# A change to a kernel

A Trainium2 kernel in raw Bass. Each change is traced through the code before it is run; then its result is given, and at the end why.

## The inputs

From the reference program:

~~~python
D_MODEL = 1024
BATCH = 1
SEQ = 1024
DEPTH = 1
HEAD_DIM = 64
N_HEADS = 8
N_KV_HEADS = 2
GQA_GROUP = N_HEADS // N_KV_HEADS
WINDOW = 128
BLOCK = 128
ROT_DIM = HEAD_DIM // 4
ROPE_THETA = 500000.0
ATTN_WIDTH = N_HEADS * HEAD_DIM
KV_WIDTH = N_KV_HEADS * HEAD_DIM
CHUNK = 128
G_GROUPS = 8
G_GROUP_DIM = 64
G_WIDTH = G_GROUPS * G_GROUP_DIM
Q_END = ATTN_WIDTH
K_END = Q_END + KV_WIDTH
V_END = K_END + KV_WIDTH
Z_END = V_END + 2 * G_WIDTH
GA_END = Z_END + D_MODEL
IN_COLS = GA_END + D_MODEL
N_GROUPS = 4
EXPERTS_PER_GROUP = 8
N_EXPERTS = N_GROUPS * EXPERTS_PER_GROUP
TOP_K = 2
D_EXPERT = 512
EPS = 1e-5
NEG_INF = -1e30
kernel_name = "hybrid_swa_sink_chunked_gmlp_hier_moe"
_drawn_inputs = setup_inputs
def setup_inputs(seed: int = 0) -> dict:
    key = jax.random.key(seed)
    ks = jax.random.split(key, 24)
    n = lambda k, shape, scale: jax.random.normal(k, shape, jnp.float32) * scale
    return {
        "x": n(ks[0], (BATCH, SEQ, D_MODEL), 1.0),
        "norm1_g": 1.0 + n(ks[1], (DEPTH, D_MODEL), 0.05),
        "w_in": n(ks[2], (DEPTH, D_MODEL, IN_COLS), D_MODEL ** -0.5),
        "attn_sinks": n(ks[3], (DEPTH, N_HEADS), 1.0),
        "gmlp_ln_g": 1.0 + n(ks[4], (DEPTH, G_WIDTH), 0.05),
        "gmlp_ln_b": n(ks[5], (DEPTH, G_WIDTH), 0.05),
        "gmlp_ws": n(ks[6], (DEPTH, G_GROUPS, CHUNK, CHUNK), CHUNK ** -0.5),
        "gmlp_bs": 1.0 + n(ks[7], (DEPTH, G_GROUPS, CHUNK), 0.1),
        "w_attn_branch": n(ks[8], (DEPTH, ATTN_WIDTH, D_MODEL), ATTN_WIDTH ** -0.5),
        "w_gmlp_branch": n(ks[9], (DEPTH, G_WIDTH, D_MODEL), G_WIDTH ** -0.5),
        "w_out": n(ks[10], (DEPTH, D_MODEL, D_MODEL), D_MODEL ** -0.5),
        "norm2_g": 1.0 + n(ks[11], (DEPTH, D_MODEL), 0.05),
        "router_group_w": n(ks[12], (DEPTH, D_MODEL, N_GROUPS), D_MODEL ** -0.5),
        "router_group_b": n(ks[13], (DEPTH, N_GROUPS), 0.01),
        "router_expert_w": n(ks[14], (DEPTH, D_MODEL, N_EXPERTS), D_MODEL ** -0.5),
        "router_expert_b": n(ks[15], (DEPTH, N_EXPERTS), 0.01),
        "expert_w_gate": n(ks[16], (DEPTH, N_EXPERTS, D_MODEL, D_EXPERT), D_MODEL ** -0.5),
        "expert_w_up": n(ks[17], (DEPTH, N_EXPERTS, D_MODEL, D_EXPERT), D_MODEL ** -0.5),
        "expert_w_down": n(ks[18], (DEPTH, N_EXPERTS, D_EXPERT, D_MODEL), D_EXPERT ** -0.5),
        "final_norm_g": 1.0 + n(ks[19], (D_MODEL,), 0.05),
    }
def setup_inputs(seed=0):
    import zlib
    import numpy as np
    out = dict(_drawn_inputs(seed))
    spreads = {}
    factors = {'attn_sinks': 6.922, 'router_group_b': 5.232, 'router_expert_b': 4.779}
    for name, (base, spread) in spreads.items():
        noise = np.random.default_rng([zlib.crc32(name.encode()), seed]).standard_normal(out[name].shape)
        drawn = base * np.exp(spread * noise) if base else spread * noise
        out[name] = __import__('jax').numpy.asarray(drawn.astype(out[name].dtype))
    for name, factor in factors.items():
        out[name] = (out[name] * factor).astype(out[name].dtype)
    return out
~~~

## The kernel

This version passes the check below. Parts that the changes do not touch are left out, as marked.

~~~python
from contextlib import ExitStack
import numpy as np
import concourse.bass as bass
from concourse import mybir
F32 = mybir.dt.float32
F32R = mybir.dt.float32r
BF16 = mybir.dt.bfloat16
I32 = mybir.dt.int32
ACT = mybir.ActivationFunctionType
ALU = mybir.AluOpType
AX_X = mybir.AxisListType.X
P = 128
SEQ = 1024
D = 1024
KT = D // P
TILES = SEQ // P
HEADS, KV_HEADS, HD = 8, 2, 64
PAIRS = HEADS // KV_HEADS
ROT = HD // 4
QKV = HEADS * HD + 2 * KV_HEADS * HD
GW = 512
GROUPS = 8
# ... lines 23 to 28 left out
NE = N_GRP * PER_GRP
F = 512
EPS = 1e-5
NEG = -1e30
# ... lines 33 to 38 stand in the diff
SLAB_A, SLAB_B, SLAB_C0, SLAB_C1, SLAB_E0, SLAB_E1, SLAB_O, SLAB_X = 0, 3, 7, 10, 13, 16, 19, 23
SLAB_TAIL = SLAB_X + 6 * NE - 2
SLAB_OVER = SLAB_TAIL + 2
C_ID, C_IOTA, C_TRI, C_COS, C_SIN = 0, 128, 256, 384, 512
C_REV32, C_REV4, C_IOTA32, C_P, C_TILE, C_J = 640, 672, 676, 708, 709, 717
C_END = C_J + MAX_OVER + 1
# ... lines 45 to 65 left out
    before = np.where(p[:, None] < p[None], 0, NEG)
# ... lines 67 to 72 left out
def wait(eng, sem, count):
    if type(count) is int and count <= 0:
        return
    eng.wait_ge(sem, count)
def wait_apart(eng, sem, count, carrier, more=()):
    apart = type(count) is not int
    if apart:
        eng.drain()
    for s, c in [(sem, count), *more]:
# ... lines 82 to 88 stand in the diff
    body(0, 1, False, False)
    for work in between[1:]:
        work()
# ... lines 92 to 97 stand in the diff
          w_gmlp_branch, w_out, norm2_g, router_group_w, router_group_b, router_expert_w,
          router_expert_b, expert_w_gate, expert_w_up, expert_w_down, final_norm_g, consts, masks,
          out, debug):
    def scratch(name, cols):
        if name in debug:
            return debug[name]
        return nc.dram_tensor(name, (SEQ, cols), F32, kind="Internal").ap()
    qkv_d = scratch("qkv_d", QKV)
    z_d = scratch("z_d", 2 * GW)
    ao_d = scratch("ao_d", HEADS * HD)
    g_d = scratch("g_d", GW)
    am_d = scratch("am_d", D)
    mixed_d = scratch("mixed_d", D)
    h2_d = scratch("h2_d", D)
    acc_d = scratch("acc_d", D)
    x_rows = x[0]
    out_rows = out[0]
# ... lines 115 to 118 left out
    slabs = [win[:, 0:4, 0:HALF], win[:, 4:8, 0:HALF], win[:, :, HALF:QKV]]
# ... lines 120 to 130 left out
    with ExitStack() as ctx:
# ... lines 132 to 135 left out
        def sem(name):
            return ctx.enter_context(nc.semaphore(name))
        raw = sb("raw", [P, RAW_SLOTS, SLAB])
# ... lines 139 to 145 left out
        arena = sb("arena", [P, 6144])
        con = sb("con", [P, C_END])
# ... lines 148 to 151 left out
        wsT = sb("wsT", [P, GROUPS, P])
# ... lines 153 to 155 left out
        g1 = sb("g1", [P, KT])
# ... lines 157 to 163 left out
        mhalf = sb("mhalf", [P, 1])
        epsc = sb("epsc", [P, 1])
        scrap = sb("scrap", [P, 1])
        scrap_a = sb("scrap_a", [P, 1])
        meansq = sb("meansq", [P, 2])
        rstd = sb("rstd", [P, TILES])
        hrstd = sb("hrstd", [P, TILES])
        rstd2 = sb("rstd2", [P, 2])
        lnst = sb("lnst", [P, 6])
        lnmv = sb("lnmv", [P, 2, 2])
        lnrs = sb("lnrs", [P, 2])
        ident = con[:, C_ID:C_ID + P]
        pX = ps("pX", [P, 2, HALF])
        pA = [ps("pA0", [P, 2, HALF]), ps("pA1", [P, 2, HALF])]
        p6 = ps("p6", [P, HALF])
        p7 = ps("p7", [P, HALF])
        def area(base, at, *shape):
            n = int(np.prod(shape))
            v = base[:, at:at + n]
            if len(shape) == 1:
                return v
            names = "abc"[:len(shape)]
            return v.rearrange(f"p ({' '.join(names)}) -> p {' '.join(names)}", **dict(zip(names, shape)))
        a_x = area(arena, 0, 2, D)
        a_junk = area(arena, 2048, 512).bitcast(BF16)
        a_rot = area(arena, 2560, 2, 160)
        a_qkv = area(arena, 2880, 2, QKV)
        m_in = area(arena, 4416, M_END)
        b_qT = area(arena, 0, PAIRS, P)
        b_kT = area(arena, 512, KV_HEADS, 2 * P)
# ... lines 194 to 226 stand in the diff
        e_grow = sb("e_grow", [P, 1], I32)
# ... lines 228 to 233 left out
        o_sel = sb("o_sel", [P, NE])
# ... lines 235 to 242 stand in the diff
            "x_turned", "xgt_done", "sq_done", "eps_done", "rstd_done"))
        tile_done, act_evac, dve_evac, rope_done = (sem(n) for n in ("tile_done", "act_evac", "dve_evac", "rope_done"))
        qkv_out = [sem("qkv_out0"), sem("qkv_out1")]
        qkv_in = [sem("qkv_in0"), sem("qkv_in1")]
        qk_turned, qT_done, kT_done, s_done, nmax_done, exp_done, p_turned, pT_done, pv_done, o_done = (sem(n) for n in (
            "qk_turned", "qT_done", "kT_done", "s_done", "nmax_done", "exp_done", "p_turned", "pT_done", "pv_done", "o_done"))
        sink_arg, sink_exp, zv_done, hrstd_done = sem("sink_arg"), sem("sink_exp"), sem("zv_done"), sem("hrstd_done")
        z_out = [sem("z_out0"), sem("z_out1")]
        ao_out = [sem("ao_out0"), sem("ao_out1")]
        src_in = [sem("src_in0"), sem("src_in1")]
        z_in = [sem("z_in0"), sem("z_in1")]
        am_in = [sem("am_in0"), sem("am_in1")]
        g_out = [sem("g_out0"), sem("g_out1")]
        gate_out = [sem("gate_out0"), sem("gate_out1")]
        src_turned, hi_src, lo_src = (sem(n) for n in ("src_turned", "hi_src", "lo_src"))
# ... lines 258 to 264 stand in the diff
        r_dve, r_act, r_pe, route_done = sem("r_dve"), sem("r_act"), sem("r_pe"), sem("route_done")
        pos_copied, hot_done, tab_done, tab_read, row_copied, xs_in, xs_turned, hi_xs, lo_xs = (sem(n) for n in (
            "pos_copied", "hot_done", "tab_done", "tab_read", "row_copied", "xs_in", "xs_turned", "hi_xs", "lo_xs"))
# ... lines 268 to 275 stand in the diff
        def expert_slab(e, j):
            if type(e) is int and e == 0:
                return SLAB_X + j, 0
            if type(e) is int and e == NE:
                return SLAB_TAIL + j - 4, 0
            return SLAB_X - 2 + j, e
        def over_slab(item, j):
            return SLAB_OVER + j, item
        def freed(base, times=0):
# ... lines 285 to 295 left out
        def rows(t):
            return bass.ds(t * P, P)
        def split_hi(act, base, times=0):
# ... lines 299 to 301 left out
        def split_lo(dve, base, times=0):
# ... lines 303 to 307 left out
        def slab_ready(pe, base, times=0):
# ... lines 309 to 319 left out
        def _(sp):
            def load(src, base, times=0):
                wait(sp, hi_conv, base + times * 6 - RAW_SLOTS + 1)
                wait(sp, lo_conv, base + times * 6 - RAW_SLOTS + 1)
                dst = raw[:, base % RAW_SLOTS, :].rearrange("p (k n) -> p k n", n=src.shape[-1])
                sp.dma_start(dst, src).then_inc(raw_in[base % RAW_SLOTS], 16)
# ... lines 326 to 341 stand in the diff
            n_over = sp.value_load(over_n[0:1, 0:1], min_val=0, max_val=MAX_OVER)
            with sp.Fori(0, MAX_OVER) as item:
                with sp.If(n_over > item):
                    e = sp.value_load(over_ei[0:1, bass.ds(item, 1)], min_val=0, max_val=NE - 1)
# ... lines 346 to 360 stand in the diff
            pool.dma_start(bs[:], gmlp_bs).then_inc(small_in, 16)
            pool.dma_start(sinks[:], attn_sinks.broadcast_to([P, HEADS])).then_inc(small_in, 16)
            pool.dma_start(router_w[:, :, 0:N_GRP], router_group_w[0].rearrange("(k p) n -> p k n", p=P)).then_inc(small_in, 16)
# ... lines 364 to 366 left out
            def inverse_root(src, eps_sem, eps_count, dst, done):
                nc.gpsimd.tensor_tensor(src, src, epsc[:], ALU.add).then_inc(eps_sem, 1)
                wait(pool, eps_sem, eps_count)
                nc.gpsimd.tensor_tensor(dst, src, mhalf[:], ALU.pow).then_inc(done, 1)
            def stage_a(pair, u, first, last):
# ... lines 372 to 479 stand in the diff
                nc.gpsimd.tensor_copy(e_pos[:], pos[:, bass.ds(m, 1), :].rearrange("p a i -> p (a i)")).then_inc(pos_copied, 1)
                wait_apart(pool, pos_copied, m + 1, carry)
# ... lines 482 to 522 left out
            with pool.Fori(0, MAX_OVER) as item:
                with pool.If(n_over > item):
                    one_hot(item + NE, [(over_pos, item + 1)])
                    gather(item + NE)
# ... lines 527 to 551 stand in the diff
                nc.scalar.activation(sth[:, 4 * h:4 * h + 4, :], xgt[:, 4 * h:4 * h + 4, rows(t_next)], ACT.Copy).then_inc(hi_half, 1)
            def square_a(t, u, pair):
                wait(act, x_in[u], 16 * pair + 16)
                wait(act, rstd_done, t - 1)
                wait(act, sq_done, t)
                nc.scalar.activation(a_junk, a_x[:, u, :], ACT.Square, scale=D ** -0.5,
                                     accum_out=meansq[:, u:u + 1]).then_inc(sq_done, 1)
# ... lines 559 to 565 left out
            def stage_a(pair, u, first, last):
                t = 2 * pair + u
                if not last:
                    square_a(t + 1, 1 - u, pair + u)
                    wait(act, xgt_done, t + 2)
                for h in range(2):
                    stage_half(0, 0 if last else t + 1, half_no(0, t + 1, h), h)
                wait(act, half_free, half_no(0, t, 1) + 1)
                wait(act, rstd_done, t + 1)
                wait(act, qkv_out[u], 16 * pair)
                scale = rstd[:, bass.ds(t, 1)]
                nc.scalar.activation(a_qkv[:, u, 0:512].rearrange("p (j m d) -> p m j d", m=2, d=HD),
                                     pA[u][:, 0, :].rearrange("p (m j d) -> p m j d", m=2, d=HD), ACT.Copy, scale=scale)
                nc.scalar.activation(a_qkv[:, u, 512:QKV], pA[u][:, 1, 0:256], ACT.Copy, scale=scale).then_inc(act_evac, 1)
# ... lines 580 to 613 left out
            for c_stage in range(4):
                gmlp = c_stage == 0
                base = 8 * c_stage
                half_stage = 2 + c_stage
                if gmlp:
# ... lines 619 to 625 stand in the diff
                    t = 2 * pair + u
                    wait(act, src_turned, base + t + 1)
                    nc.scalar.copy(bth[:, :, :].rearrange("p k t -> p (k t)"), pX[:, 0, :]).then_inc(hi_src, 1)
                    if gmlp and not last:
                        gelu(t + 1, 1 - u, pair + u)
                    if not (last and c_stage == 3):
                        for h in range(2):
                            stage_half(half_stage, 0 if last else t + 1, half_no(half_stage, t + 1, h), h)
                    wait(act, half_free, half_no(half_stage, t, 1) + 1)
# ... lines 635 to 642 stand in the diff
            def stage_mix(t, h):
                wait(act, mix_turned, 2 * t + h + 1)
# ... lines 645 to 654 left out
            def stage_o(pair, u, first, last):
                t = 2 * pair + u
                if not last:
                    stage_mix(t + 1, 0)
                if not first:
                    h2T(t - 1)
                if not last:
                    stage_mix(t + 1, 1)
                wait(act, x2_done, t + 1)
                wait(act, rstd2_done, t - 1)
                wait(act, sq2_done, t)
                nc.scalar.activation(junk, o_x2, ACT.Square, scale=D ** -0.5, accum_out=meansq[:, u:u + 1]).then_inc(sq2_done, 1)
# ... lines 667 to 721 left out
            with act.Fori(0, MAX_OVER) as item:
                with act.If(n_over > item):
                    stage_xs(item + NE, item)
                    for j in range(6):
                        split_hi(act, *over_slab(item, j))
# ... lines 727 to 739 stand in the diff
            V.memset(epsc[:], EPS)
            V.memset(mhalf[:], -0.5).then_inc(mh_set, 1)
# ... lines 742 to 746 left out
            def x_to_sbuf(t):
                wait(dve, x_turned, t + 1)
                V.tensor_tensor(xgt[:, :, rows(t)], pX[:, :, :].rearrange("p a (k t) -> p (a k) t", t=P),
                                g1[:].unsqueeze(2).broadcast_to([P, KT, P]), ALU.mult).then_inc(xgt_done, 1)
            def stage_half(t_next, n, h):
                wait(dve, hi_half, n + 1)
# ... lines 753 to 759 stand in the diff
# ... lines 760 to 770 left out
            def stage_a(pair, u, first, last):
                t = 2 * pair + u
                if not last:
                    x_to_sbuf(t + 1)
                    wait(dve, xgt_done, t + 2)
                for h in range(2):
                    stage_half(0 if last else t + 1, half_no(0, t + 1, h), h)
                wait(dve, act_evac, t + 1)
                heads = a_qkv[:, u, 0:640].rearrange("p (h d) -> p h d", d=HD)
                prod = a_rot[:, 0, :].rearrange("p (h d) -> p h d", d=ROT)
# ... lines 781 to 786 stand in the diff
                dve.drain()
                V.tensor_tensor(heads[:, :, 0:ROT], prod, turn, ALU.add).then_inc(rope_done, 1)
# ... lines 789 to 794 left out
            def stage_b(pair, u, first, last):
# ... lines 796 to 803 left out
                def maxima(j):
# ... lines 805 to 808 left out
                    V.scalar_tensor_tensor(out=nmax[:, 2 * j:2 * j + 2], in0=nmax[:, 2 * j:2 * j + 2], scalar=-(HD ** -0.5),
                                           in1=nsinks[:, 2 * j:2 * j + 2], op0=ALU.mult, op1=ALU.min).then_inc(nmax_done, 1)
                def keep_pT(j):
                    wait(dve, p_turned, 4 * t + j + 1)
                    wait(dve, pv_done, 4 * t + j - 1)
                    V.tensor_copy(b_pT[:, j % 2, :], (p6, p7)[j % 2][:]).then_inc(pT_done, 1)
                maxima(0)
                maxima(1)
# ... lines 817 to 839 left out
            for c_stage in range(4):
                gmlp, adds = c_stage == 0, c_stage >= 2
                base = 8 * c_stage
# ... lines 843 to 853 stand in the diff
                    V.tensor_tensor(v, v, chan[:, 0, :], ALU.mult)
# ... lines 855 to 861 left out
                def stage_c(pair, u, first, last):
# ... lines 863 to 871 left out
                    if gmlp and not last:
# ... lines 873 to 883 stand in the diff
                    wait(dve, act_evac, 2 * TILES + base + t + 1)
                    gated = V.scalar_tensor_tensor(out=c_out[:, u, :], in0=c_out[:, u, :], scalar=1.0, in1=pA[u][:, 1, :],
                                                   op0=ALU.add, op1=ALU.mult)
# ... lines 887 to 893 stand in the diff
# ... lines 894 to 906 left out
            def stage_o(pair, u, first, last):
                t = 2 * pair + u
                if not last:
# ... lines 910 to 918 stand in the diff
                wait(dve, rstd2_done, t + 1)
                wait(dve, h2_out, 16 * t)
                wait(dve, h2_turned, t)
                V.scalar_tensor_tensor(out=o_h2, in0=o_x2, scalar=rstd2[:, u:u + 1],
                                       in1=chan[:, :, :].rearrange("p a n -> p (a n)"),
                                       op0=ALU.mult, op1=ALU.mult).then_inc(h2_done, 1)
# ... lines 925 to 1060 left out
            with dve.Fori(3, NE - 2) as e:
                step(e)
# ... lines 1063 to 1070 stand in the diff
                    V.tensor_tensor(picked, route[:, 0:NE, :, :].rearrange("p e i c -> p (i c) e"),
                                    o_sel[:].unsqueeze(1).broadcast_to([P, TILES * 5, NE]), ALU.mult)
# ... lines 1073 to 1085 left out
                        split_lo(dve, *over_slab(item, j))
# ... lines 1087 to 1100 stand in the diff
            def turn_x(t, u, pair):
                wait(pe, x_in[u], 16 * pair + 16)
# ... lines 1103 to 1214 left out
            for c_stage in range(4):
# ... lines 1216 to 1223 left out
                def stage_c(pair, u, first, last):
# ... lines 1225 to 1227 left out
                    for h in range(2):
# ... lines 1229 to 1233 left out
                        if h == 0:
# ... lines 1235 to 1241 stand in the diff
                    if gmlp:
                        wait(pe, ln_done, t + 1)
# ... lines 1244 to 1250 stand in the diff
                    wait(pe, lo_src, base + t + 1)
# ... lines 1252 to 1393 left out
def kernel(**inputs):
# ... lines 1395 to 1402 left out
    for name, a in given:
        arrays[f"in_{name}_dram"] = a
        args.append(nc.dram_tensor(f"in_{name}_dram", a.shape, mybir.dt.from_np(a.dtype), kind="ExternalInput").ap())
    args.append(nc.dram_tensor("out_0_dram", (1, SEQ, D), F32, kind="ExternalOutput").ap())
# ... lines 1407 to 1410 left out
~~~

## The check

Each version is built for the chip and then run in the instruction-level simulator with its race detector on. The run must end, and the outputs must be finite and agree with the reference within bounds. A version can fail by a data race, a semaphore race, a deadlock, NaN or inf, wrong values, a read of memory that it has not written, or a refusal by the build. The simulator fills memory that was never written with NaN and refuses most reads of bytes that still belong to an earlier tile.

## Change 1, to the kernel above

~~~diff
--- before.py
+++ after.py
@@ -33,6 +33,7 @@
 HALF = 512
 SLAB = 2048
 RAW_SLOTS, SPLIT_SLOTS = 3, 6
+PARTS = 4
 MAX_OVER = 2 * SEQ // P - 1
 ITEMS = NE + MAX_OVER
 FAR = 4096
@@ -82,7 +83,7 @@
         wait(eng, s, c)
     if apart:
         carrier()
-def over_tiles(eng, body, between=()):
+def over_tiles(eng, body, between=(), before_last=None):
     body(0, 0, True, False)
     for work in between[:1]:
         work()
@@ -92,6 +93,8 @@
     with eng.Fori(1, TILES // 2 - 1) as pair:
         body(pair, 0, False, False)
         body(pair, 1, False, False)
+    if before_last:
+        before_last()
     body(TILES // 2 - 1, 0, False, False)
     body(TILES // 2 - 1, 1, False, True)
 def build(nc, x, norm1_g, w_in, attn_sinks, gmlp_ln_g, gmlp_ln_b, gmlp_ws, gmlp_bs, w_attn_branch,
@@ -194,33 +197,33 @@
         b_p = area(arena, 1024, 2, 512)
         b_pT = area(arena, 2048, 2, 512)
         b_z = area(arena, 3072, 2, GW)
-        b_o = area(arena, 4096, GW // 2)
         b_qkv = area(arena, 4608, 2, QKV)
         b_v = sb("b_v", [P, 2, P])
         b_out = sb("b_out", [P, HEADS * HD])
-        c_z = area(arena, 0, 2, 2 * GW)
-        c_src = area(arena, 2048, 2, HALF)
-        c_out = area(arena, 3072, 2, HALF)
-        o_mix = area(arena, 4096, 2, D)
-        o_x = area(arena, 0, D)
-        o_x2 = area(arena, 1024, D)
-        o_h2 = area(arena, 2048, D)
-        o_h2T = area(arena, 3072, KT, P)
-        f_x = a_x
-        f_y = area(arena, 2048, 2, D)
+        c_src = [area(arena, 4608, HALF), area(arena, 1024, HALF)]
+        c_z = [area(arena, 5120, 2 * GW), area(arena, 0, 2 * GW)]
+        c_out = area(arena, 1536, 2, HALF)
+        c_g = area(arena, 2560, 2, GW)
+        o_mix = area(arena, 2560, 2, D)
+        o_x = area(arena, 0, 2, D)
+        o_x2 = area(arena, 5120, D)
         late = xgt[:, :, :].rearrange("p k t -> p (k t)")
+        o_h2T = area(late, 1024, KT, P)
+        o_h2 = area(late, 2048, D)
         e_xs = area(late, 0, D)
         e_y = area(late, 1024, D)
         e_hid = area(late, 2048, F)
         e_sil = area(late, 2560, F)
         gf = area(late, 3072, D)
         e_hot = area(late, 4096, 512).bitcast(BF16).rearrange("p (i s) -> p i s", i=TILES)
-        route = area(arena, 5120, ITEMS * TILES * 5 // 2).bitcast(BF16).rearrange("p (m i c) -> p m i c", m=ITEMS, i=TILES)
+        route = area(arena, 0, ITEMS * TILES * 5 // 2).bitcast(BF16).rearrange("p (m i c) -> p m i c", m=ITEMS, i=TILES)
         pos = area(late, 4608, ITEMS, TILES)
         logits = area(late, 4992, TILES, N_GRP + NE)
         junk = area(late, 5280, 512).bitcast(BF16)
         r = [area(late, 5792 + 256 * n, TILES, NE) for n in range(8)]
         small = area(late, 7840, 16, TILES)
+        f_x = [raw[:, n, :].rearrange("p (i n) -> p i n", n=D) for n in range(RAW_SLOTS)]
+        f_x.append(area(arena, 4096, 2, D))
         e_ws = sb("e_ws", [P, ITEMS])
         e_row = sb("e_row", [P, ITEMS], I32)
         e_tab = sb("e_tab", [P, 5])
@@ -235,8 +238,8 @@
         raw_in = [sem(f"raw_in{n}") for n in range(RAW_SLOTS)]
         hi_conv, lo_conv, slab_free = sem("hi_conv"), sem("lo_conv"), sem("slab_free")
         hi_half, lo_half, half_free = sem("hi_half"), sem("lo_half"), sem("half_free")
-        con_in, mask_in, ws_in, small_in, chan_in, g2_in, gf_in = (sem(n) for n in (
-            "con_in", "mask_in", "ws_in", "small_in", "chan_in", "g2_in", "gf_in"))
+        con_in, g1_in, mask_in, ws_in, small_in, chan_in, g2_in, gf_in = (sem(n) for n in (
+            "con_in", "g1_in", "mask_in", "ws_in", "small_in", "chan_in", "g2_in", "gf_in"))
         setup_done, ws_turned, ws_kept, mh_set = sem("setup_done"), sem("ws_turned"), sem("ws_kept"), sem("mh_set")
         x_in = [sem("x_in0"), sem("x_in1")]
         x_turned, xgt_done, sq_done, eps_done, rstd_done = (sem(n) for n in (
@@ -258,7 +261,7 @@
         gelu_done, ln_stat, ln_eps, ln_rstd, ln_done, mix_done, g_done = (sem(n) for n in (
             "gelu_done", "ln_stat", "ln_eps", "ln_rstd", "ln_done", "mix_done", "g_done"))
         mix_in = [sem("mix_in0"), sem("mix_in1")]
-        ox_in = sem("ox_in")
+        ox_in = [sem("ox_in0"), sem("ox_in1")]
         mix_turned, x2_done, sq2_done, eps2_done, rstd2_done, h2_done, h2_turned, h2T_done, log_done, log_read = (sem(n) for n in (
             "mix_turned", "x2_done", "sq2_done", "eps2_done", "rstd2_done", "h2_done", "h2_turned", "h2T_done", "log_done", "log_read"))
         acc_out, h2_out = sem("acc_out"), sem("h2_out")
@@ -268,8 +271,7 @@
         sil_done, hid_done, hid_turned, hi_hid, lo_hid, y_done, srow_copied, y_out = (sem(n) for n in (
             "sil_done", "hid_done", "hid_turned", "hi_hid", "lo_hid", "y_done", "srow_copied", "y_out"))
         over_pos = sem("over_pos")
-        f_in = [sem("f_in0"), sem("f_in1")]
-        f_out = [sem("f_out0"), sem("f_out1")]
+        f_in, f_out, moe_done = [sem(f"f_in{n}") for n in range(PARTS)], sem("f_out"), sem("moe_done")
         f_sq, f_eps, f_rstd, f_norm = sem("f_sq"), sem("f_eps"), sem("f_rstd"), sem("f_norm")
         def half_no(stage, t, h):
             return 16 * stage + 2 * t + h
@@ -326,16 +328,123 @@
             def expert(w, e, j):
                 rows_ = SLAB // w.shape[-1] * P
                 return w[0, bass.ds(e, 1), j * rows_:(j + 1) * rows_, :].rearrange("a (k p) n -> p (a k) n", p=P)
-            for n in range(SLAB_X):
-                load(slabs[n], n)
-            def gate_up(e):
-                for j in range(4):
-                    load(expert((expert_w_gate, expert_w_up)[j // 2], e, j % 2), *expert_slab(e, j))
-            gate_up(0)
-            with sp.Fori(1, NE) as e:
-                gate_up(e)
-                for j in range(2):
-                    load(expert(expert_w_down, e - 1, j), *expert_slab(e, 4 + j))
+            def load_slabs(*numbers):
+                for n in numbers:
+                    if n < SLAB_X:
+                        load(slabs[n], n)
+                    else:
+                        e, j = (0, n - SLAB_X) if n < SLAB_X + 4 else (1, n - SLAB_X - 4)
+                        load(expert((expert_w_gate, expert_w_up)[j // 2], e, j % 2), n)
+            def ahead(t):
+                return not (type(t) is int and t > TILES - 3)
+            sp.dma_start(a_x[:, 0, :], x_rows[0:P, :]).then_inc(x_in[0], 16)
+            load_slabs(0, 1, 2)
+            sp.dma_start(a_x[:, 1, :], x_rows[P:2 * P, :]).then_inc(x_in[1], 16)
+            load_slabs(3, 4, 5)
+            def load_qkv(t, u, count):
+                wait(sp, qkv_out[u], count)
+                sp.dma_start(b_qkv[:, u, :], qkv_d[rows(t), :]).then_inc(qkv_in[u], 16)
+            def stage_a(pair, u, first, last):
+                t = 2 * pair + u
+                if ahead(t):
+                    wait(sp, x_turned, t + 1)
+                    wait(sp, sq_done, t + 1)
+                    sp.dma_start(a_x[:, u, :], x_rows[rows(t + 2), :]).then_inc(x_in[u], 16)
+                wait(sp, rope_done, t + 1)
+                sp.dma_start(qkv_d[rows(t), :], a_qkv[:, u, :]).then_inc(qkv_out[u], 16)
+            def prepare_b():
+                load_slabs(6, 7, 8)
+                sp.wait_ge(setup_done, 1)
+                load_qkv(0, 0, 16)
+                load_qkv(1, 1, 16)
+            over_tiles(sp, stage_a, before_last=prepare_b)
+            def load_src(c_stage, t, u, pair):
+                if c_stage >= 2:
+                    wait(sp, g_out[u], 16 * pair + 16)
+                else:
+                    wait(sp, ao_out[u], 16 * pair + 16)
+                sp.dma_start(c_src[u], (g_d if c_stage >= 2 else ao_d)[rows(t), :]).then_inc(src_in[u], 16)
+            def load_z(t, u, pair):
+                wait(sp, z_out[u], 16 * pair + 16)
+                sp.dma_start(c_z[u], z_d[rows(t), :]).then_inc(z_in[u], 16)
+            def load_sum(c_stage, t, u, pair):
+                wait(sp, gate_out[u], 64 * (c_stage - 2) + 16 * pair + 16)
+                col = (c_stage - 2) * HALF
+                sp.dma_start(c_z[u][:, 0:HALF], am_d[rows(t), col:col + HALF]).then_inc(am_in[u], 16)
+            def stage_b(pair, u, first, last):
+                t = 2 * pair + u
+                if ahead(t):
+                    wait(sp, kT_done, t + 1)
+                    load_qkv(t + 2, u, 16 * pair + 32)
+                if last:
+                    sp.wait_ge(kT_done, TILES)
+                    load_src(0, 0, 0, 0)
+                    load_z(0, 0, 0)
+                wait(sp, act_evac, TILES + t + 1)
+                sp.dma_start(z_d[rows(t), :], b_z[:, :, :].rearrange("p a n -> p (a n)")).then_inc(z_out[u], 16)
+                if last:
+                    sp.wait_ge(p_turned, 4 * TILES)
+                    load_src(0, 1, 1, 0)
+                    load_z(1, 1, 0)
+                wait(sp, o_done, t + 1)
+                sp.dma_start(ao_d[rows(t), :], b_out[:]).then_inc(ao_out[u], 16)
+            over_tiles(sp, stage_b, before_last=lambda: load_slabs(9, 10, 11))
+            def load_mix(t, u):
+                sp.dma_start(o_mix[:, u, :], mixed_d[rows(t), :]).then_inc(mix_in[u], 16)
+            for c_stage in range(4):
+                gmlp, adds, col = c_stage == 0, c_stage >= 2, (c_stage % 2) * HALF
+                base = 8 * c_stage
+                dst_d = mixed_d if adds else am_d
+                def stage_c(pair, u, first, last):
+                    t = 2 * pair + u
+                    if ahead(t):
+                        wait(sp, src_turned, base + t + 1)
+                        load_src(c_stage, t + 2, u, pair + 1)
+                    elif c_stage < 3:
+                        wait(sp, src_turned, base + t + 1)
+                        load_src(c_stage + 1, u, u, 0)
+                    else:
+                        wait(sp, gate_out[u], 64 * 3 + 16)
+                        load_mix(u, u)
+                    if gmlp:
+                        wait(sp, g_done, t + 1)
+                        sp.dma_start(g_d[rows(t), :], c_g[:, u, :]).then_inc(g_out[u], 16)
+                        if ahead(t):
+                            load_z(t + 2, u, pair + 1)
+                    wait(sp, dve_evac, base + t + 1)
+                    sp.dma_start(dst_d[rows(t), col:col + HALF], c_out[:, u, :]).then_inc(gate_out[u], 16)
+                    if adds and ahead(t):
+                        load_sum(c_stage, t + 2, u, pair + 1)
+                    if not ahead(t) and c_stage in (1, 2):
+                        load_sum(c_stage + 1, u, u, 0)
+                n0 = (12, 16, 19, 22)[c_stage]
+                over_tiles(sp, stage_c, [lambda: load_slabs(12)] if gmlp else [],
+                           before_last=lambda: load_slabs(*((13, 14, 15) if gmlp else (n0, n0 + 1, n0 + 2))))
+            def load_ox(t, u):
+                sp.dma_start(o_x[:, u, :], x_rows[rows(t), :]).then_inc(ox_in[u], 16)
+            load_ox(0, 0)
+            for u in range(2):
+                sp.wait_ge(gate_out[u], 16 * 16)
+            load_ox(1, 1)
+            def stage_o(pair, u, first, last):
+                t = 2 * pair + u
+                if ahead(t):
+                    wait(sp, mix_turned, 2 * t + 2)
+                    load_mix(t + 2, u)
+                wait(sp, x2_done, t + 1)
+                sp.dma_start(acc_d[rows(t), :], o_x2).then_inc(acc_out, 16)
+                if ahead(t):
+                    load_ox(t + 2, u)
+                wait(sp, h2_done, t + 1)
+                sp.dma_start(h2_d[rows(t), :], o_h2).then_inc(h2_out, 16)
+            over_tiles(sp, stage_o, before_last=lambda: load_slabs(25, 26, 27))
+            def expert_step(e, slabs_of):
+                for j in slabs_of:
+                    w = (expert_w_gate, expert_w_up, expert_w_down)[j // 2]
+                    load(expert(w, e - 1 if j > 3 else e, j % 2), *expert_slab(e, j))
+            expert_step(1, range(1, 6))
+            with sp.Fori(2, NE) as e:
+                expert_step(e, range(6))
             for j in range(2):
                 load(expert(expert_w_down, NE - 1, j), *expert_slab(NE, 4 + j))
             sp.wait_ge(route_done, 1)
@@ -346,15 +455,20 @@
                     for j in range(6):
                         w = (expert_w_gate, expert_w_up, expert_w_down)[j // 2]
                         load(expert(w, e, j % 2), *over_slab(item, j))
-            sp.nop()
+            two = TILES // PARTS
+            def part_rows(d, n):
+                return d[n * two * P:(n + 1) * two * P, :].rearrange("(i p) n -> p i n", p=P)
+            sp.wait_ge(moe_done, 1)
+            for n in range(PARTS):
+                sp.dma_start(f_x[n], part_rows(acc_d, n)).then_inc(f_in[n], 16)
+            for n in range(PARTS):
+                sp.wait_ge(f_norm, (n + 1) * two)
+                sp.dma_start(part_rows(out_rows, n), f_x[n]).then_inc(f_out, 16)
+            sp.wait_ge(f_out, 16 * PARTS)
         @block.gpsimd
         def _(pool):
             def carry():
                 nc.gpsimd.tensor_tensor(scrap[:], mhalf[:], mhalf[:], ALU.add)
-            pool.dma_start(a_x[:, 0, :], x_rows[0:P, :]).then_inc(x_in[0], 16)
-            pool.dma_start(con[:], consts).then_inc(con_in, 16)
-            pool.dma_start(g1[:], norm1_g).then_inc(small_in, 16)
-            pool.dma_start(a_x[:, 1, :], x_rows[P:2 * P, :]).then_inc(x_in[1], 16)
             pool.dma_start(m_in, masks).then_inc(mask_in, 16)
             pool.dma_start(chan[:].rearrange("p a n -> p (a n)").rearrange("p (g q) -> p g q", q=P),
                            gmlp_ws[0].rearrange("g q p -> q g p")).then_inc(ws_in, 16)
@@ -372,108 +486,23 @@
                 t = 2 * pair + u
                 wait_apart(pool, sq_done, t + 1, carry)
                 inverse_root(meansq[:, u:u + 1], eps_done, t + 1, rstd[:, bass.ds(t, 1)], rstd_done)
-                if not (type(t) is int and t > TILES - 3):
-                    wait_apart(pool, x_turned, t + 1, carry)
-                    pool.dma_start(a_x[:, u, :], x_rows[rows((t + 2)), :]).then_inc(x_in[u], 16)
-                wait_apart(pool, rope_done, t + 1, carry)
-                pool.dma_start(qkv_d[rows(t), :], a_qkv[:, u, :]).then_inc(qkv_out[u], 16)
             pool.wait_ge(mh_set, 1)
             over_tiles(pool, stage_a)
             pool.wait_ge(ws_turned, 1)
             for n, v in enumerate((gmlp_ln_g, gmlp_ln_b)):
                 pool.dma_start(chan[:, n, :], v.broadcast_to([P, GW])).then_inc(chan_in, 16)
-            def load_qkv(t, u, count):
-                wait_apart(pool, qkv_out[u], count, carry)
-                pool.dma_start(b_qkv[:, u, :], qkv_d[rows(t), :]).then_inc(qkv_in[u], 16)
-            pool.wait_ge(setup_done, 1)
-            load_qkv(0, 0, 16)
-            load_qkv(1, 1, 16)
-            def stage_b(pair, u, first, last):
+            def ln_root(pair, u, first, last):
                 t = 2 * pair + u
-                if not (type(t) is int and t > TILES - 3):
-                    wait_apart(pool, kT_done, t + 1, carry)
-                    load_qkv(t + 2, u, 16 * pair + 32)
-                wait_apart(pool, act_evac, TILES + t + 1, carry)
-                pool.dma_start(z_d[rows(t), :], b_z[:, :, :].rearrange("p a n -> p (a n)")).then_inc(z_out[u], 16)
-                wait_apart(pool, o_done, t + 1, carry)
-                pool.dma_start(ao_d[rows(t), :], b_out[:]).then_inc(ao_out[u], 16)
-            over_tiles(pool, stage_b)
-            for c_stage in range(4):
-                gmlp, col = c_stage == 0, (c_stage % 2) * HALF
-                adds = c_stage >= 2
-                base = 8 * c_stage
-                src_d = g_d if adds else ao_d
-                ready = g_out if adds else ao_out
-                dst_d = mixed_d if adds else am_d
-                cols = slice(col, col + HALF)
-                def load_src(t, u, pair):
-                    wait_apart(pool, ready[u], 16 * (TILES // 2) if adds or not gmlp else 16 * pair + 16, carry)
-                    pool.dma_start(c_src[:, u, :], src_d[rows(t), :]).then_inc(src_in[u], 16)
-                def load_extra(t, u, pair):
-                    if gmlp:
-                        wait_apart(pool, z_out[u], 16 * pair + 16, carry)
-                        pool.dma_start(c_z[:, u, :], z_d[rows(t), :]).then_inc(z_in[u], 16)
-                    if adds:
-                        wait(pool, gate_out[u], 64 * (c_stage - 1))
-                        pool.dma_start(c_z[:, u, 0:HALF], am_d[rows(t), cols]).then_inc(am_in[u], 16)
-                if c_stage == 0:
-                    pool.wait_ge(o_done, TILES)
-                    pool.wait_ge(z_out[0], 64)
-                    pool.wait_ge(z_out[1], 64)
-                else:
-                    wait(pool, src_turned, base)
-                    wait(pool, dve_evac, base)
-                for u in range(2):
-                    load_src(u, u, 0)
-                    load_extra(u, u, 0)
-                def ln_root(t, u):
-                    wait_apart(pool, ln_stat, t + 1, carry)
-                    inverse_root(lnmv[:, u, 1:2], ln_eps, t + 1, lnrs[:, u:u + 1], ln_rstd)
-                if gmlp:
-                    ln_root(0, 0)
-                def stage_c(pair, u, first, last):
-                    t = 2 * pair + u
-                    more = not (type(t) is int and t > TILES - 3)
-                    if gmlp and not last:
-                        ln_root(t + 1, 1 - u)
-                    if more:
-                        wait_apart(pool, src_turned, base + t + 1, carry)
-                        load_src(t + 2, u, pair + 1)
-                    if gmlp:
-                        wait_apart(pool, g_done, t + 1, carry)
-                        pool.dma_start(g_d[rows(t), :], c_z[:, u, 0:GW]).then_inc(g_out[u], 16)
-                        if more:
-                            wait_apart(pool, g_out[u], 16 * pair + 16, carry)
-                            load_extra(t + 2, u, pair + 1)
-                    wait_apart(pool, dve_evac, base + t + 1, carry)
-                    pool.dma_start(dst_d[rows(t), cols], c_out[:, u, :]).then_inc(gate_out[u], 16)
-                    if adds and more:
-                        load_extra(t + 2, u, pair + 1)
-                over_tiles(pool, stage_c)
-            def load_mix(t, u):
-                pool.dma_start(o_mix[:, u, :], mixed_d[rows(t), :]).then_inc(mix_in[u], 16)
-            def load_ox(t):
-                pool.dma_start(o_x, x_rows[rows(t), :]).then_inc(ox_in, 16)
+                wait_apart(pool, ln_stat, t + 1, carry)
+                inverse_root(lnmv[:, u, 1:2], ln_eps, t + 1, lnrs[:, u:u + 1], ln_rstd)
+            over_tiles(pool, ln_root)
+            pool.wait_ge(ln_done, TILES)
             pool.dma_start(chan[:].rearrange("p a n -> p (a n)"), norm2_g.broadcast_to([P, D])).then_inc(g2_in, 16)
-            load_ox(0)
-            for u in range(2):
-                pool.wait_ge(gate_out[u], 16 * 16)
-            load_mix(0, 0)
-            load_mix(1, 1)
-            def stage_o(pair, u, first, last):
+            def norm2_root(pair, u, first, last):
                 t = 2 * pair + u
-                if not (type(t) is int and t > TILES - 3):
-                    wait_apart(pool, mix_turned, 2 * t + 2, carry)
-                    load_mix(t + 2, u)
-                wait_apart(pool, x2_done, t + 1, carry)
-                pool.dma_start(acc_d[rows(t), :], o_x2).then_inc(acc_out, 16)
-                if not last:
-                    load_ox(t + 1)
                 wait_apart(pool, sq2_done, t + 1, carry)
                 inverse_root(meansq[:, u:u + 1], eps2_done, t + 1, rstd2[:, u:u + 1], rstd2_done)
-                wait_apart(pool, h2_done, t + 1, carry)
-                pool.dma_start(h2_d[rows(t), :], o_h2).then_inc(h2_out, 16)
-            over_tiles(pool, stage_o)
+            over_tiles(pool, norm2_root)
             pool.dma_start(gf, final_norm_g.rearrange("(a n) -> a n", a=1).broadcast_to([P, D])).then_inc(gf_in, 16)
             def one_hot(m, more=()):
                 wait_apart(pool, tab_done, m, carry, more)
@@ -527,25 +556,19 @@
                     scatter(item + NE)
                     wait_apart(pool, y_out, (item + NE + 1) * 16, carry)
             pool.wait_ge(y_out, 16 * NE)
-            def load_f(t, u):
-                pool.dma_start(f_x[:, u, :], acc_d[rows(t), :]).then_inc(f_in[u], 16)
-            load_f(0, 0)
-            load_f(1, 1)
-            def stage_f(pair, u, first, last):
-                t = 2 * pair + u
-                wait_apart(pool, f_sq, t + 1, carry)
-                inverse_root(meansq[:, u:u + 1], f_eps, t + 1, rstd2[:, u:u + 1], f_rstd)
-                wait_apart(pool, f_norm, t + 1, carry)
-                pool.dma_start(out_rows[rows(t), :], f_y[:, u, :]).then_inc(f_out[u], 16)
-                if not (type(t) is int and t > TILES - 3):
-                    load_f(t + 2, u)
-            over_tiles(pool, stage_f)
-            pool.wait_ge(f_out[0], 64)
-            pool.wait_ge(f_out[1], 64)
+            nc.gpsimd.tensor_tensor(scrap[:], mhalf[:], mhalf[:], ALU.add).then_inc(moe_done, 1)
+            for n in range(PARTS):
+                pool.wait_ge(f_sq, 2 * n + 2)
+                cols = slice(2 * n, 2 * n + 2)
+                nc.gpsimd.tensor_tensor(rstd[:, cols], rstd[:, cols], epsc[:].broadcast_to([P, 2]), ALU.add).then_inc(f_eps, 1)
+                pool.wait_ge(f_eps, n + 1)
+                nc.gpsimd.tensor_tensor(hrstd[:, cols], rstd[:, cols], mhalf[:].broadcast_to([P, 2]), ALU.pow).then_inc(f_rstd, 1)
         @block.scalar
         def _(act):
             def carry():
                 nc.scalar.activation(scrap_a[:], epsc[:], ACT.Copy)
+            act.dma_start(con[:], consts).then_inc(con_in, 16)
+            act.dma_start(g1[:], norm1_g).then_inc(g1_in, 16)
             act.wait_ge(mh_set, 1)
             def stage_half(stage, t_next, n, h):
                 wait(act, half_free, n - 1)
@@ -619,7 +642,7 @@
                     split_hi(act, 9)
                 def gelu(t, u, pair):
                     wait(act, z_in[u], 16 * pair + 16)
-                    nc.scalar.activation(c_z[:, u, :], c_z[:, u, :], ACT.Gelu_apprx_tanh).then_inc(gelu_done, 1)
+                    nc.scalar.activation(c_z[u], c_z[u], ACT.Gelu_apprx_tanh).then_inc(gelu_done, 1)
                 if gmlp:
                     gelu(0, 0, 0)
                 def stage_c(pair, u, first, last):
@@ -635,8 +658,6 @@
                     wait(act, gate_out[u], 64 * c_stage + 16 * pair)
                     if first and gmlp:
                         act.wait_ge(hrstd_done, 1)
-                        act.wait_ge(z_out[0], 64)
-                        act.wait_ge(z_out[1], 64)
                     nc.scalar.activation(c_out[:, u, :], pA[u][:, 0, :], ACT.Tanh, scale=hrstd[:, bass.ds(t, 1)]).then_inc(act_evac, 1)
                 n0 = (SLAB_C0, SLAB_C1, SLAB_E0, SLAB_E1)[c_stage] + 3
                 over_tiles(act, stage_c, [lambda n=n: split_hi(act, n) for n in (n0, n0 + 1, n0 + 2)])
@@ -727,13 +748,10 @@
                     silu(item + NE, item)
                     stage_hid(item + NE, item)
                     scaled_y(item + NE, item)
-            def stage_f(pair, u, first, last):
-                t = 2 * pair + u
-                wait(act, f_in[u], 16 * pair + 16)
-                wait(act, f_rstd, t - 1)
+            for t in range(TILES):
+                act.wait_ge(f_in[t // 2], 16)
                 wait(act, f_sq, t)
-                nc.scalar.activation(junk, f_x[:, u, :], ACT.Square, scale=D ** -0.5, accum_out=meansq[:, u:u + 1]).then_inc(f_sq, 1)
-            over_tiles(act, stage_f)
+                nc.scalar.activation(junk, f_x[t // 2][:, t % 2, :], ACT.Square, scale=D ** -0.5, accum_out=rstd[:, t:t + 1]).then_inc(f_sq, 1)
         @block.vector
         def _(dve):
             V = nc.vector
@@ -753,7 +771,8 @@
                 wait(dve, half_free, n - 1)
                 V.tensor_sub(stl[:, 4 * h:4 * h + 4, :], xgt[:, 4 * h:4 * h + 4, rows(t_next)],
                              sth[:, 4 * h:4 * h + 4, :].bitcast(F32)).then_inc(lo_half, 1)
-            dve.wait_ge(small_in, 16 * 7)
+            dve.wait_ge(small_in, 16 * 6)
+            dve.wait_ge(g1_in, 16)
             V.tensor_scalar(nsinks[:], sinks[:], -1.0, None, ALU.mult)
             x_to_sbuf(0)
             split_lo(dve, 0)
@@ -781,6 +800,7 @@
                 turn = a_rot[:, 1, :].rearrange("p (h d) -> p h d", d=ROT)
                 def table(c0, lo, n):
                     return con[:, bass.ds(t * ROT + c0 + lo, n)].unsqueeze(1).broadcast_to([P, 10, n])
+                wait(dve, rope_done, t)
                 V.tensor_tensor(prod, heads[:, :, 0:ROT], table(C_COS, 0, ROT), ALU.mult)
                 V.tensor_tensor(turn[:, :, 0:8], heads[:, :, 8:16], table(C_SIN, 0, 8), ALU.mult)
                 V.tensor_tensor(turn[:, :, 8:16], heads[:, :, 0:8], table(C_SIN, 8, 8), ALU.mult)
@@ -843,11 +863,11 @@
                 half_stage = 2 + c_stage
                 def ln_stats(t, u):
                     wait(dve, gelu_done, t + 1)
-                    V.bn_stats(lnst[:], c_z[:, u, GW:2 * GW])
+                    V.bn_stats(lnst[:], c_z[u][:, GW:2 * GW])
                     dve.drain()
                     V.bn_aggr(lnmv[:, u, :], lnst[:]).then_inc(ln_stat, 1)
                 def ln_apply(t, u):
-                    v = c_z[:, u, GW:2 * GW]
+                    v = c_z[u][:, GW:2 * GW]
                     wait(dve, ln_rstd, t + 1)
                     V.tensor_scalar(v, v, lnmv[:, u, 0:1], lnrs[:, u:u + 1], ALU.subtract, ALU.mult)
                     dve.drain()
@@ -873,11 +893,15 @@
                         ln_apply(t + 1, 1 - u)
                     if gmlp:
                         wait(dve, mix_done, t + 1)
-                        v = c_z[:, u, GW:2 * GW]
+                        v = c_z[u][:, GW:2 * GW]
                         V.tensor_tensor(v.rearrange("p (g d) -> p g d", g=GROUPS), p6[:].rearrange("p (g d) -> p g d", g=GROUPS),
                                         bs[:].unsqueeze(2).broadcast_to([P, GROUPS, GW // GROUPS]), ALU.add)
                         dve.drain()
-                        V.tensor_tensor(c_z[:, u, 0:GW], c_z[:, u, 0:GW], v, ALU.mult).then_inc(g_done, 1)
+                        if first:
+                            dve.wait_ge(z_out[0], 64)
+                            dve.wait_ge(z_out[1], 64)
+                        wait(dve, g_out[u], 16 * pair)
+                        V.tensor_tensor(c_g[:, u, :], c_z[u][:, 0:GW], v, ALU.mult).then_inc(g_done, 1)
                     if staged:
                         stage_half(0 if last else t + 1, half_no(half_stage, t + 1, 1), 1)
                     wait(dve, tile_done, base + t + 1)
@@ -887,7 +911,7 @@
                     if adds:
                         dve.drain()
                         wait(dve, am_in[u], 64 * (c_stage - 2) + 16 * pair + 16)
-                        gated = V.tensor_tensor(c_out[:, u, :], c_out[:, u, :], c_z[:, u, 0:HALF], ALU.add)
+                        gated = V.tensor_tensor(c_out[:, u, :], c_out[:, u, :], c_z[u][:, 0:HALF], ALU.add)
                     gated.then_inc(dve_evac, 1)
                 n0 = (SLAB_C0, SLAB_C1, SLAB_E0, SLAB_E1)[c_stage] + 3
                 over_tiles(dve, stage_c, [lambda n=n: split_lo(dve, n) for n in (n0, n0 + 1, n0 + 2)])
@@ -910,9 +934,9 @@
                     stage_mix(t + 1, 0)
                     stage_mix(t + 1, 1)
                 wait(dve, half_free, half_no(6, t, 1) + 1)
-                wait(dve, ox_in, 16 * t + 16)
+                wait(dve, ox_in[u], 16 * pair + 16)
                 wait(dve, acc_out, 16 * t)
-                V.tensor_tensor(o_x2, pA[u][:, :, :].rearrange("p a n -> p (a n)"), o_x, ALU.add).then_inc(x2_done, 1)
+                V.tensor_tensor(o_x2, pA[u][:, :, :].rearrange("p a n -> p (a n)"), o_x[:, u, :], ALU.add).then_inc(x2_done, 1)
                 if not first:
                     keep_logits(t - 1)
                 wait(dve, x2_done, t + 1)
@@ -1063,8 +1087,8 @@
             for e in range(NE - 2, NE + 1):
                 step(e)
             n_over = dve.value_load(over_n[0:1, 0:1], min_val=0, max_val=MAX_OVER)
-            picked = area(arena, 0, TILES * 5, NE)
-            ppicked = area(arena, 1280, TILES, NE)
+            picked = area(arena, 1024, TILES * 5, NE)
+            ppicked = area(arena, 2304, TILES, NE)
             with dve.Fori(0, MAX_OVER) as item:
                 with dve.If(n_over > item):
                     then(V.tensor_scalar(o_sel[:], con[:, C_IOTA32:C_IOTA32 + NE], over_e[:, bass.ds(item, 1)], None, ALU.is_equal))
@@ -1087,14 +1111,10 @@
                     hidden(item + NE, item)
                     stage_hid(item + NE, item)
             dve.wait_ge(gf_in, 16)
-            def stage_f(pair, u, first, last):
-                t = 2 * pair + u
-                wait(dve, f_in[u], 16 * pair + 16)
-                wait(dve, f_rstd, t + 1)
-                wait(dve, f_out[u], 16 * pair)
-                V.scalar_tensor_tensor(out=f_y[:, u, :], in0=f_x[:, u, :], scalar=rstd2[:, u:u + 1], in1=gf,
+            for t in range(TILES):
+                dve.wait_ge(f_rstd, t // 2 + 1)
+                V.scalar_tensor_tensor(out=f_x[t // 2][:, t % 2, :], in0=f_x[t // 2][:, t % 2, :], scalar=hrstd[:, t:t + 1], in1=gf,
                                        op0=ALU.mult, op1=ALU.mult).then_inc(f_norm, 1)
-            over_tiles(dve, stage_f)
         @block.tensor
         def _(pe):
             T = nc.tensor
@@ -1235,7 +1255,7 @@
                             wait(pe, src_in[u], 64 * c_stage + 16 * pair + 16)
                             wait(pe, lo_src, base + t)
                             for k in range(4):
-                                last_ = T.transpose(pX[:, 0, k * P:(k + 1) * P], c_src[:, u, k * P:(k + 1) * P], ident)
+                                last_ = T.transpose(pX[:, 0, k * P:(k + 1) * P], c_src[u][:, k * P:(k + 1) * P], ident)
                             last_.then_inc(src_turned, 1)
                     if last:
                         pe.drain().then_inc(slab_free, 2)
@@ -1244,7 +1264,7 @@
                         wait(pe, g_done, t)
                         for g in range(GROUPS):
                             lo = g * (GW // GROUPS)
-                            last_ = T.matmul(p6[:, lo:lo + 64], wsT[:, g, :], c_z[:, u, GW + lo:GW + lo + 64], start=True, stop=True)
+                            last_ = T.matmul(p6[:, lo:lo + 64], wsT[:, g, :], c_z[u][:, GW + lo:GW + lo + 64], start=True, stop=True)
                         last_.then_inc(mix_done, 1)
                     slab_ready(pe, slab0 + 2)
                     wait(pe, hi_src, base + t + 1)
~~~

### Trace

**Step 1. Hunks in order.**
- `PARTS = 4`. `over_tiles` gains `before_last`, called ahead of pair 3.
- Arena layout: `b_o` goes. `c_src`, `c_z` become lists; `c_g` is new; `c_out`, `o_mix`, `o_x2`, `route` move, and `o_x` gets two slots. `o_h2`, `o_h2T` move to `late`. `f_x` becomes three `raw` slots plus arena 4096.
- Semaphores: `g1_in`, two `ox_in`, four `f_in`, one `f_out`, `moe_done`.
- SP takes over the tile loads and stores of all stages, interleaved with slab loads.
- Pool keeps roots, broadcasts, gather and scatter, and signals `moe_done`.
- ACT loads `con`, `g1`, loses the `z_out` waits, and gets a static final loop.
- DVE waits for 6 small loads plus `g1_in`, waits on `rope_done`, writes `c_g`, and scales `f_x` in place.
- `picked`, `ppicked` move; PE operands are renamed.

**Step 2. Slab numbers and SP blocking.** `load` of n needs both conversion counts at n-2.
- Start: 0, 1, 2 need nothing; 3, 4, 5 need 1, 2, 3, the slabs of stage A.
- `prepare_b`: slab 8 needs 6. Even if slabs 3 to 5 were converted at the end of A, ACT and DVE can finish A. Tiles 6 and 7 need only `qkv_out[u]` at 48, from stores at t=0 to 5, and x tiles 6 and 7 were loaded at t=4, 5. The `setup_done` wait cannot close a cycle.
- B: slab 11 needs 9. C0 opens with `split_hi(act, 9)`, so 0 to 8 are converted earlier. Slots 1 and 2 for 7 and 8 are free after A. The `between` list of B is left out.
- C0: slab 12 needs 10, and 9 is converted at C0's start; ACT reads 12 after body(0,1). Slab 15 needs 13, and 10 to 12 are converted before the loop. C1, C2, C3 load 16-18, 19-21, 22-24, needing 16, 19, 22, matched by n0 = 13, 16, 19.
- O: slab 27 needs 25. `expert_slab(1,0)` is 21+6 = 27, the same number as `load_slabs` gives. `expert_step(1, range(1, 6))` is 28 to 32, then e=2 begins at 33. No slab is skipped or doubled.

**Step 3. Stage A.** `a_x[u]` is reloaded after `x_turned` and `sq_done` at t+1, so both readers are done. `a_rot` reuse has `wait(dve, rope_done, t)`. Does the early `b_qkv` (4608..6144) meet `a_qkv` (2880..4416)? They are disjoint; `m_in` is covered by `setup_done`. Tile 0's `qkv_in` now implies only `rope_done` 6. DVE writes over `a_x` and `a_junk` still follow ACT's squares, since square 7 precedes evac 6, and DVE waits `act_evac`. For `a_qkv` under `b_z` and `b_pT`, the old load waited only for 16, which never covered the stores of tiles 6 and 7. The line that waits for them is left out, and it still counts the same semaphore.

**Step 4. B into C0.** At t=7 SP waits `kT_done` 8, then fills `c_src[0]` (4608..5120) and `c_z[0]` (5120..6144), both over `b_qkv`. The ring reload of a whole `b_qkv` slot uses the same condition, so V is already taken. After `p_turned` 32 it fills `c_z[1]` (0..1024, over `b_qT`, `b_kT`) and `c_src[1]` (1024..1536, over `b_p[0]`). The scores precede the last p transpose, so both are dead.

`c_out` (1536..2560) covers `b_p[1]` and `b_pT[0]`. ACT writes it after PE's C0 tile, which follows pv on the in-order PE. Losing the `z_out` waits there leaves `c_out` clear of `b_z` (3072..4096). `c_g` (2560..3584) does meet `b_z`; DVE waits both `z_out` at 64 on the first tile.

**Step 5. C loops.**
- `c_g[u]` is rewritten after `g_out[u]` at 16*pair: t=0 none, t=2 16, t=6 48. One store per semaphore is in flight.
- `load_z(t+2)` follows `g_done` t+1, after the last reader of `c_z[u]`.
- `load_src`: C0 t=6 waits `src_turned` 7, then loads C1's tile 0. In C2 and C3, `g_out[u]` at 16*pair+16 names the matching tile's store.
- `load_sum(2,0,0,0)` waits `gate_out[0]` 16, C0's tile 0; `load_sum(3,0,0,0)` waits 80, C1's tile 0. `am_in[u]` gets four increments of 16 a stage, as DVE's 64*(c-2) formula expects.
- Is the early `load_mix(0,0)` too early? It waits 208: 192 after C2, plus C3's first store, so both column halves exist. `o_mix` (2560..4608) covers `c_g`, whose stores SP saw finish at 64 when fetching source tiles 6 and 7. It ends where `c_src[0]` begins.

**Step 6. Stage O.** `o_x[0]` lies on `c_z[1]`, released by `dve_evac` 32. `o_x[1]` (1024..2048) covers `c_src[1]` and half of `c_out[0]`; both `gate_out` at 256 precede it. `o_x2` is on dead `c_z[0]`. `o_h2` and `o_h2T` lie on `xgt`, last read by C3's halves, before O's first product.

Pool no longer waits `h2_done`: may `rstd2[u]` be overwritten while DVE reads tile t-2? SP waits `h2_done` t-1 before issuing acc store t-1, and DVE waits `acc_out` 16*t before x2 of tile t. ACT's square and the root follow. The chain closes.

`chan` gets norm2 after `ln_done` 8, past every layer-norm read.

**Step 7. MoE areas.** `route` is 47*8*5/2 = 940 words, below `picked` at 1024. `picked` ends at 2304, `ppicked` at 2560. `e_y` and `e_hid` reuse the `o_h2T` and `o_h2` bytes. Pool's waits on `h2_out` and `acc_out` before gather and scatter are left out; their counts are unchanged.

**Step 8. Final stage.** `moe_done` follows all `y_out` waits, so scatters have landed, as a DMA's full increment means landed data (the Trainium skill's DMA page). The experts that used every slab are done, so `raw` is free. `raw` holds 2048 = 2*1024 words per slot. ACT waits `f_in`; Pool waits `f_sq` 2, 4, 6, 8; DVE waits `f_rstd`, covering the load and ACT's reads before the in-place write. SP stores after `f_norm` 2, 4, 6, 8 and waits 64.

**Step 9. Setup counts.** Six small loads remain: three printed and three left-out lines. `g1` has its own wait. `con_in` still gets 16. `b_o` has no printed use.

**Step 10. Weighing.** No fault follows from the printed lines. The riskiest new accesses are the B-to-C0 prefetches over `b_qkv` and `b_qT`, closed by `sp.wait_ge(kT_done, TILES)` and `sp.wait_ge(p_turned, 4 * TILES)`. What remains is risk in left-out lines, mainly slab conversions in B and O. The forecast is a pass.

Verdict before the run: it passes the check (chance of passing: 80 in 100).

### Result

The version failed with a data race.

~~~text
RaceCondition: Single-core race (core 0)
WRITE(arena) without proper synchronization with prior op READ(arena) that updates qkv_out0 to 64, but this WRITE only waited on qkv_out0 >= 48. The prior op is SDMA packets on HWDGE queue of SP (qSPDynamicHW) engines 0,1,2,3,4,5,6,7,8,9,10,11,12,13,14,15 (#25 on engine 0).
Prior Instruction I-140 :  SP DMACopy wait:S[rope_done]>=7 out=[dt.float32@qkv_d_set+589824:[[768, 128], [1, 768]]] in=[dt.float32@arena_set+2880:[[6144, 128], [1, 768]]] queue=qSPDynamicHW mode=Copy oob_is_err=True cce_op=AluOpType.bypass single_packet=False ant_dge_precooked=True  update:S[qkv_out0]+=16
Current Instruction I-3114 : DVE TensorCopy wait:S[p_turned]>=2 out=[dt.float32@arena_set+2560:[[6144, 128], [1, 512]]] in=[dt.float32@p7_set:[[512, 128], [1, 512]]]  update:S[pT_done]++1
~~~

## Trying a fix

The racing read is SP's store of `a_qkv[:, 0, :]` for tile 6 (I-140, `rope_done` 7, rows from 589824 = 768 * 768), which brings `qkv_out0` to 64. The racing write is DVE's first `b_pT[:, 1, :]` copy, words 2560 to 3072; `a_qkv[:, 0, :]` begins at 2880. DVE knows only count 48. Before the change, Pool issued `load_qkv(0, 0, 16)` after both last stores, on the same queue: within each ring the load's write follows the stores' reads, so `qkv_in` carried that order. `prepare_b` issues the loads before the stores of tiles 6 and 7. A repair must put those stores before stage B's writes; `b_z` also overlaps `a_qkv`, and its writes are unprinted. Moving the two loads behind the loop, with counts of 64, restores the order for both.

~~~diff
--- before.py
+++ after.py
@@ -356,7 +356,7 @@
                 load_slabs(6, 7, 8)
                 sp.wait_ge(setup_done, 1)
-                load_qkv(0, 0, 16)
-                load_qkv(1, 1, 16)
             over_tiles(sp, stage_a, before_last=prepare_b)
+            load_qkv(0, 0, 64)
+            load_qkv(1, 1, 64)
             def load_src(c_stage, t, u, pair):
                 if c_stage >= 2:
~~~

SP starts tile 0's load only when all four stores of `a_qkv[:, 0, :]` have landed, and tile 1's likewise for slot 1, so work that waits on `qkv_in` follows those reads. Each slot gets four stores of 16, hence 64, and none depends on stage B, so no deadlock follows. Slab loads stay early. The remaining risk is a later race that this one hid, or a `b_z` write whose left-out wait is not tied to `qkv_in` or `qkv_out`; a pass is likelier. Chance of passing: 75 in 100.

The patched version passed the check.

The pass bears out that issuing the first qkv loads ahead of the last stores was the fault. The patch moves both loads and raises both counts at once, so the run does not tell the two measures apart; the patched version was not run on a chip. The patch cures the race but over-orders: each first qkv load loses its overlap with its own slot's last store. "before stage B's writes" is too wide: `b_pT[:, 0, :]`, for one, ends at 2560, clear of `a_qkv`. A wait in `keep_pT` could serve `b_pT`. That `qkv_in` reaches the `b_z` writes was a guess at left-out lines.

## Why change 1 failed

The deciding rule is in the Trainium skill's DMA page: when a later descriptor on one engine's queue completes, an earlier one there has finished reading. The completion of a load says nothing about a store issued after that load. Before the change, Pool's queue order likely protected these bytes that way, through left-out `qkv_in` waits. A chip has the same unordered overwrite and could store damaged q columns of tile 6, the first 192 of its row; not run.

The trace in hindsight. Step 3 went wrong. It found "`a_qkv` under `b_z` and `b_pT`", then closed with "the old load waited only for 16, which never covered the stores of tiles 6 and 7", and relied on an unseen wait. The count was indeed 16, but the old load's place behind those stores in Pool's queue likely covered their reads: both the stores and the load span 128 partitions, so they use the same 16 engines. The printed `keep_pT` holds no `qkv_out` wait, so the unseen line could not be taken to cover `b_pT` as well. Step 10 inherited the error: it found no fault, and it left this overwrite out of its riskiest accesses.

Step 2 checked moving the loads ahead only for deadlock, not for what they had ordered. Step 6 is also inexact: `o_x[:, 1, :]` (1024..2048) covers all of `c_out[:, 0, :]` (1536..2048), not half; its `gate_out` waits still cover that.

To carry over. When a prefetch moves ahead of stores on the same DMA queue, list the buffers whose reuse relied on that load landing after those stores' reads, and check that something still orders each store's reads before the first overwrite, such as a wait on the store's full count, or a wait on the full count of a DMA queued behind it on every ring that the store uses.
